# A change to a kernel

A Trainium2 kernel in Tile. Each change is traced through the code before it is run; then its result is given, and at the end why.

## The inputs

From the reference program:

~~~python
D_MODEL = 1024
BATCH = 1
SEQ = 1024
DEPTH = 1
DEC_BATCH = 8
DEC_SEQ = 8
PAST_LEN = 8192
PAGE_SIZE = 128
MIX_WIDTH = D_MODEL // 2
HEAD_SIZE = 64
N_HEADS = MIX_WIDTH // HEAD_SIZE
D_DECAY_LORA = 64
D_AAA_LORA = 64
D_MV_LORA = 32
D_GATE_LORA = 128
POOL_WIDTH = D_MODEL // 2
POOL_WINDOWS = (2, 4, 8, 16)
N_POOL_GROUPS = len(POOL_WINDOWS)
POOL_GROUP = POOL_WIDTH // N_POOL_GROUPS
POOL_BUF = max(POOL_WINDOWS) - 1
D_FF = 4 * D_MODEL
N_BRANCHES = 2
RWKV_COLS = 3 * MIX_WIDTH + D_DECAY_LORA + D_AAA_LORA + D_GATE_LORA
IN_COLS = RWKV_COLS + POOL_WIDTH + N_BRANCHES * D_MODEL
RWKV_SPLITS = (MIX_WIDTH, 2 * MIX_WIDTH, 3 * MIX_WIDTH,
               3 * MIX_WIDTH + D_DECAY_LORA, 3 * MIX_WIDTH + D_DECAY_LORA + D_AAA_LORA)
NORM_EPS = 1e-6
GN_EPS = 64e-5
kernel_name = "rwkv7_pool_gated_hybrid_step"
V_NAMES = ("v0", "v1", "v2")
~~~

The reference program's inputs, by name, type and shape:

~~~text
x_prompt: float32 [1, 1024, 1024]
x_sample: float32 [8, 8, 1024]
state_shift: float32 [1, 8, 1792]
state_pool: float32 [1, 8, 15, 512]
state_wkv: float32 [1, 8, 8, 64, 64]
c_prompt: float32 [1, 1024]
c_sample: float32 [8, 1024]
w_ada_mix: float32 [1, 1024, 3072]
b_ada_mix: float32 [1, 3072]
norm_mix: float32 [1, 1024]
w_in: float32 [1, 1024, 4352]
mu_shift: float32 [1, 1792]
w0: float32 [1, 512]
w2: float32 [1, 64, 512]
a0: float32 [1, 512]
a2: float32 [1, 64, 512]
g2: float32 [1, 128, 512]
v0: float32 [0, 512]
v1: float32 [0, 512, 32]
v2: float32 [0, 32, 512]
k_k: float32 [1, 512]
k_a: float32 [1, 512]
r_k: float32 [1, 8, 64]
ln_w: float32 [1, 512]
ln_b: float32 [1, 512]
pool_w: float32 [1, 4, 128, 128]
pool_scale: float32 [1, 512]
w_br_rwkv: float32 [1, 512, 1024]
w_br_pool: float32 [1, 512, 1024]
w_out: float32 [1, 1024, 1024]
w_ada_mlp: float32 [1, 1024, 3072]
b_ada_mlp: float32 [1, 3072]
norm_mlp: float32 [1, 1024]
w_ff1: float32 [1, 1024, 4096]
w_ff2: float32 [1, 4096, 1024]
norm_final: float32 [1024]
~~~

## The kernel

This version passes the check below. Parts that the changes do not touch are left out, as marked.

~~~python
import math
from contextlib import ExitStack
import numpy as np
import concourse.bass as bass
import concourse.tile as tile
from concourse import mybir
F32 = mybir.dt.float32
F32R = mybir.dt.float32r
BF16 = mybir.dt.bfloat16
AF = mybir.ActivationFunctionType
ALU = mybir.AluOpType
AX = mybir.AxisListType
PSUM = bass.MemoryType.PSUM
DRAM = bass.MemoryType.DRAM
P = 128
# ... lines 16 to 19 left out
NT = NPR + NSEQ * TS
# ... lines 21 to 28 left out
for _name, _w in (("mu", 14), ("w0", 4), ("a0", 4), ("k_k", 4), ("k_a", 4), ("r_k", 4), ("ln_w", 4), ("ln_b", 4),
                  ("pool_scale", 4), ("norm_mix", 8), ("norm_mlp", 8), ("norm_final", 8), ("b_mix", 24), ("b_mlp", 24)):
# ... lines 31 to 65 left out
class Pace:
    def __init__(self):
        self.t = 0.0
    def run(self, back, fore=(), until=lambda: False):
        live = {i: 0.0 for i in range(len(fore))}
        busy = True
        while (live or busy) and not until():
# ... lines 73 to 92 left out
        self.halves, self.begin, self.chunks, self.tags, self.after, self.xs = halves, begin, chunks or CH, tags, after, xs
class Unit:
    def __init__(self, w, go, after=None):
        self.w, self.go, self.after = w, go, after
class K:
    def __init__(self, tc, io):
        self.tc, self.nc, self.io = tc, tc.nc, io
# ... lines 100 to 105 left out
        self.done = set()
        self.p2 = None
    def nm(self, s):
        self.n += 1
        return f"{s}_{self.n}"
# ... lines 111 to 129 left out
    def weights(self, src, keep=None):
# ... lines 131 to 133 left out
        wp, x = (self.p2, "x") if self.deep and n % 4 > 1 else (self.wp, "")
        raw = self.wp.tile([P, 512], F32, tag="wraw", bufs=WB[0], name=self.nm("wraw"))
        nc.sync.dma_start(raw, src)
        hi = wp.tile([P, 512], F32R, tag="whi" + x, bufs=WB[1], name=self.nm("whi"))
        lo = wp.tile([P, 512], F32R, tag="wlo" + x, bufs=WB[1], name=self.nm("wlo"))
        nc.scalar.activation(hi, raw, AF.Copy)
        (nc.gpsimd if n % 2 and n >= self.solo else nc.vector).tensor_tensor(lo, raw, hi.bitcast(F32), op=ALU.subtract)
# ... lines 141 to 144 left out
    def split(self, t, src):
        nc = self.nc
        raw = self.wp.tile([P, 512], F32, tag="wraw", bufs=WB[0], name=self.nm("wraw"))
        nc.sync.dma_start(raw, src)
        hi, lo = t[:, 0:512], t[:, 512:1024]
        nc.scalar.activation(hi, raw, AF.Copy)
        nc.vector.tensor_tensor(lo, raw, hi.bitcast(F32), op=ALU.subtract)
        return [(hi[:, q * 128:(q + 1) * 128], lo[:, q * 128:(q + 1) * 128]) for q in range(4)]
    def weights_again(self, src):
        n = self.nw
        self.nw += 1
        wp, x = (self.p2, "x") if n % 4 > 1 else (self.wp, "")
        hi = wp.tile([P, 512], F32R, tag="whi" + x, bufs=WB[1], name=self.nm("whi"))
        lo = wp.tile([P, 512], F32R, tag="wlo" + x, bufs=WB[1], name=self.nm("wlo"))
# ... lines 159 to 165 left out
    def ps(self, tag):
        return self.pp.tile([P, 512], F32, tag=tag, bufs=self.pb[tag], name=self.nm(tag))
    def stream(self, jobs, order=None):
        flat = order or [(j, h) for j in jobs for h in range(len(j.halves) if isinstance(j, Job) else 1)]
        heavy = [k for k, (j, h, *qs) in enumerate(flat) if isinstance(j, Unit) or isinstance(j, Job) and (not qs or qs[0] == 0)]
        W = {}
        def load():
            if heavy:
                j, h = flat[heavy.pop(0)][:2]
# ... lines 175 to 179 left out
    def products(self, flat, W, load):
        for j, h, *qs in flat:
            if isinstance(j, Unit):
                yield from j.go(W.pop((id(j), h)))
# ... lines 184 to 187 left out
            if not isinstance(j, Job):
                yield from j()
                continue
            if h == 0 and (not qs or qs[0] == 0):
                j.consume = j.begin()
                j.pss = [self.ps(t) for _, t in zip(j.chunks, j.tags)]
# ... lines 194 to 198 left out
            for q in qs or range(4):
                for (c0, n), ps in zip(j.chunks, j.pss):
# ... lines 201 to 206 left out
            if h == last:
                for (c0, n), ps in zip(j.chunks, j.pss):
# ... lines 209 to 211 left out
    def row(self, pool, tag, bufs, dt=F32, w=NT):
        return pool.tile([P, w], dt, tag=tag, bufs=bufs, name=self.nm(tag))
    def wt(self):
        return self.row(self.p1, "wt", 5)
    def ada_load(self):
        nc = self.nc
        c = self.cp.tile([P, 8, 9], F32, name="cT")
        nc.scalar.dma_start(c, self.io["cT"])
# ... lines 220 to 225 left out
    def ada_part(self, name, g, tile_of, sb, dst, bias, blocks, gap, turn=2000, lead=0):
        nc = self.nc
        ps = self.ps("wc")
        for k2 in range(4):
            ws = []
            for i in range(2):
                ws.append(tile_of())
                if not isinstance(gap, tuple):
                    nc.sync.dma_start(ws[i], self.io[name][2 * k2 + i, g])
            yield gap[k2] if isinstance(gap, tuple) else gap if k2 else gap + lead
            for i in range(2):
                for h in range(2):
                    q = 64 * i + 32 * h
                    self.mm(ps[q:q + 32, :], self.sT[:, 2 * k2 + i, :], ws[i][:, h * 512:(h + 1) * 512], start=k2 == 0, stop=k2 == 3, tile_position=(0, q))
        nc.scalar.activation(sb, ps, AF.Copy)
        yield turn
        po = self.ps("wc")
        for i in range(4):
            self.mm(po[:, i * 18:(i + 1) * 18], sb[:, i * 128:(i + 1) * 128], self.kc("sel"), start=True, stop=True)
        b0, step = blocks[0], blocks[1] - blocks[0]
        pick = lambda t: t.rearrange("p (g h b) q -> p g h b q", h=2, b=4)[:, b0 // 8] if step == 4 else t.rearrange("p (h b) q -> p h b q", b=8)[:, 0:2, b0:b0 + 4]
        bb = pick(self.part[:, PC[bias]:PC[bias] + 24].unsqueeze(2))
        nc.vector.tensor_tensor(pick(dst), po[:, :72].rearrange("p (b h q) -> p h b q", h=2, q=9), bb.to_broadcast([P, 2, 4, 9]), op=ALU.add)
# ... lines 249 to 254 left out
    def stats(self, po, t, blocks, first, last):
        for i, b in enumerate(blocks):
            m = len(blocks) if first and i == 0 else 1
            self.mm(po[:, i:i + m], t[:, b:b + 128], self.kc("one0")[:, :m], start=first and i == 0, stop=last and i == len(blocks) - 1)
    def rms(self, po, col, blocks, out, pool):
        nc = self.nc
        k = len(blocks)
        r = self.cp.tile([P, 16], F32, tag="rt", bufs=2, name=self.nm("rt"))[:, :k]
        nc.scalar.activation(r, po[:, col:col + k], AF.Sqrt, bias=self.eps[:, 0:1], scale=1.0 / D)
        nc.vector.reciprocal(r, r)
        R = self.row(pool, "R", 1, w=(5 if pool is self.p2 else 9) * 128).rearrange("p (b j) -> p b j", j=128)
        nc.vector.tensor_copy(R[:, :k, :], r.unsqueeze(2).to_broadcast([P, k, 128]))
        yield 2000
        for i in range(0, k, 4):
            m = min(4, k - i)
            ps = self.ps("wc")
            for j in range(m):
                self.tr(ps[:, j * 128:(j + 1) * 128], R[:, i + j, :], self.kc("ident"))
            for j in range(m):
# ... lines 274 to 276 left out
                while a > 0 and blocks[i + a - 1] == blocks[i + a] - 128:
# ... lines 278 to 294 left out
    def start(self, st, order):
        nc, io = self.nc, self.io
        self.am = self.cp.tile([P, 24, 9], F32, name="am")
        g = self.cp.tile([P, 8, 9], F32, name="g1")
        aw = lambda: st.tile([P, 1024], F32, tag="aw", bufs=8, name=self.nm("aw"))
        asb = st.tile([P, 512], F32, name="asb")
        smp = st.tile([P, 8, 64], F32, name="smp")
        nc.scalar.dma_start(smp, io["xT"][:, :, NPR:NT].rearrange("k p n -> p k n"))
        blocks = self.blocks(0, NT)
        po = self.ps("w")
        rt = self.cp.tile([P, 16], F32, tag="rt", bufs=2, name=self.nm("rt"))
# ... lines 306 to 308 left out
        for kb in range(8):
            x = self.row(st, "x", 8)
            nc.sync.dma_start(x, io["xT"][kb])
            xs.append(x)
            sq = self.row(st, "sq", 3)
# ... lines 314 to 318 left out
        ws = []
        def load(i):
            for k in range(8):
                ws.append(aw())
                nc.sync.dma_start(ws[-1], io["w_ada_mix"][k, i])
# ... lines 324 to 326 left out
        rb = self.row(st, "rb", 1)
        pr, sa = slice(0, NPR), slice(NPR, NT)
        def part(i, gaps, turn):
            yield from self.ada_part("w_ada_mix", i, lambda: ws.pop(0), asb, self.am, "b_mix", (4 * i, 8 + 4 * i), gaps, turn)
# ... lines 331 to 337 left out
            for kb in range(4 * i, 4 * i + 4):
                x, h, hi, lo, sh = xs[kb], self.row(st, "h", 2)[:, pr], self.hh[kb], self.hl[kb], self.am[:, kb, 0:1]
# ... lines 340 to 346 left out
        def rest():
            yield from part(1, (0, 0, 3000, 1500), 1500)
            self.done.add("h")
        self.pace.run(back, [rest()], lambda: "h" in self.done)
        return back
    def w_in(self, b):
        return [self.io["w_in"][b][:, h * 512:(h + 1) * 512] for h in range(2)]
    def hx_rows(self):
        return self.hh, self.hl
    def px(self):
        return self.row(self.pxp, "px", 2, w=PXW)
    def rwkv_cols(self, b, act=None, tags=("mm", "mm", "mm")):
# ... lines 359 to 372 left out
        def after():
# ... lines 374 to 376 left out
            d = self.row(self.pxp, "d", 1, w=PXW)
            s = self.pxp.tile([P, 64], F32, tag="ds", bufs=1, name=self.nm("ds"))
# ... lines 379 to 389 left out
            self.done.add(("X", b))
# ... lines 391 to 397 left out
        return Job(self.w_in(b), begin, after=lambda: nc.sync.dma_start(dst, S["th"][:, :NT]), xs=self.hx_rows)
    def pool_cols(self, g):
        nc = self.nc
        S = {}
        def begin():
# ... lines 403 to 405 left out
            nc.sync.dma_start(ev[:, :, 0:15], self.io["spool"][:, g])
# ... lines 407 to 413 left out
        def after():
            px, ext = S["px"], S["ext"]
            ev = ext.rearrange("p (q t) -> p q t", t=23)
            pn = self.pxp.tile([P, 9, 15], F32, tag="pn", bufs=1, name=self.nm("pn"))
            nc.gpsimd.tensor_copy(pn[:, 0, :], px[:, NPR:NPR + 15])
            nc.gpsimd.tensor_copy(pn[:, 1:9, :], ev[:, :, 8:23])
            nc.sync.dma_start(self.io["o_np"][:, g], pn)
            W = NPR + 15
            A, B = self.row(self.pxp, "d", 1, w=PXW), self.px()
# ... lines 423 to 431 left out
            zf = self.pxp.tile([P, 16], F32, tag="zf", bufs=1, name=self.nm("zf"))
            zs = self.pxp.tile([P, 64], F32, tag="ds", bufs=1, name=self.nm("ds"))
# ... lines 434 to 442 left out
            self.done.add(("pool", g))
        return Job(self.w_in(14 + g), begin, after=after, xs=self.hx_rows)
    def psm(self):
        return self.pxp.tile([P, 184], F32, tag="psm", bufs=3, name=self.nm("psm"))
    def pools(self):
        nc = self.nc
        self.pl = {}
        for g in range(4):
            plw = self.pxp.tile([P, P], F32, tag="plw", bufs=1, name=self.nm("plw"))
            nc.sync.dma_start(plw, self.io["pool_w"][:, g * 128:(g + 1) * 128])
            yield lambda: ("pool", g) in self.done
# ... lines 454 to 467 left out
            self.done.add(("op", g))
    def front(self, f):
        nc, io = self.nc, self.io
        fs = slice(f * 128, (f + 1) * 128)
        X = lambda b: lambda: ("X", b) in self.done
        w2a2 = self.sm.tile([P, P], F32, tag="sw", bufs=2, name=self.nm("sw"))
        nc.sync.dma_start(w2a2, io["w2a2"][:, fs])
# ... lines 475 to 500 left out
        e = self.row(self.p1, "e", 1, w=1112)
# ... lines 502 to 505 left out
        end = self.sm.tile([P, 24], F32, tag="end", bufs=2, name=self.nm("end"))
        bk = self.p1.tile([P, NC, 2, 64], F32, tag="bk", bufs=1, name=self.nm("bk"))
        if f:
            yield lambda: ("c", f - 1, 0) in self.done
        for c0, n in FH:
# ... lines 511 to 524 left out
            for h, hs in enumerate(HB):
# ... lines 526 to 538 left out
    def ra(self, d, u):
# ... lines 540 to 542 left out
        ra = self.p1.tile([P, C, 2, 64], F32, tag=f"ra{C}", bufs=2 if u < 2 else 1, name=self.nm("ra"))
# ... lines 544 to 550 left out
    def scores(self, f, d):
        d["ad"], d["ao"] = self.iv(), self.sm.tile([P, 16, 32], F32, tag="ao", bufs=1, name=self.nm("ao"))
        self.nc.gpsimd.memset(d["ad"][:, NC:32, :], 0.0)
        yield from self.unit(f, d, 0)
        yield from self.bonus(f, d)
        yield from self.unit(f, d, 2)
        yield from self.unit(f, d, 1)
# ... lines 558 to 565 left out
    def unit(self, f, d, u):
# ... lines 567 to 572 left out
        if u == 1 and f:
            yield lambda: ("c", f - 1, 1) in self.done
        if u:
            self.ra(d, u)
        tl = lambda tag, shape, n=2: self.p1.tile([P, C] + shape, F32, tag=f"{tag}{C}", bufs=n if prompt else 1, name=self.nm(tag))
# ... lines 578 to 586 left out
        for a in range(0, C, 4):
# ... lines 588 to 591 left out
            for i in range(m):
                for hs, ps in zip(HB, pss):
                    self.mm(ps[:, i * 128:(i + 1) * 128], bk[hs, c0 + a + i, :, :].rearrange("p s j -> p (s j)"),
                            ra[hs, a + i, :, :].rearrange("p s j -> p (s j)"), start=True, stop=True)
            for h, (hs, ps) in enumerate(zip(HB, pss)):
# ... lines 597 to 617 left out
        for i in range(C):
            for h, hs in enumerate(HB):
                c, os = c0 + i, HB[1 - h]
                self.mm(ps[hs, i * 64:(i + 1) * 64], v[hs, c * 64:(c + 1) * 64], ident[hs, hs], start=True, stop=True)
        if prompt:
            for i in range(C):
                for h, hs in enumerate(HB):
                    os = HB[1 - h]
                    self.mm(pa[os, i * 64:(i + 1) * 64], ra[hs, i, 1, :], ident[hs, hs], start=True, stop=True, tile_position=(hs.start, os.start))
        for h, hs in enumerate(HB):
            nc.scalar.activation(uv[hs, :, h, :], cut(ps[hs, :C * 64]), AF.Copy)
        if prompt:
            nc.vector.tensor_copy(Q["at"], cut(pa))
# ... lines 631 to 638 left out
        if prompt:
            yield 800
            ps = self.ps("w")
            for i in range(C):
                for h, hs in enumerate(HB):
                    os = HB[1 - h]
                    self.mm(ps[os, i * 64:(i + 1) * 64], ak[hs, i, :], uv[hs, i, h, :], start=True, stop=True, tile_position=(hs.start, os.start))
            for h, os in enumerate((HB[1], HB[0])):
# ... lines 647 to 650 left out
        slots = lambda t: t.rearrange("p m (s t) -> p t (m s)", t=16)
# ... lines 652 to 659 left out
        at, prod, tt = layer(self.hv()), self.hv(), self.tt
# ... lines 661 to 687 left out
        at = lambda ps, g, c: ps[g, c * 32:(c + 1) * 32]
# ... lines 689 to 732 left out
    def affine(self, f, d):
        nc, z = self.nc, d["z"]
        def first(u):
# ... lines 736 to 738 left out
            for i in range(8):
                for h, os in enumerate((HB[1], HB[0])):
# ... lines 741 to 745 left out
        def second(u):
# ... lines 747 to 749 left out
            for i in range(8):
                for h, hs in enumerate(HB):
# ... lines 752 to 754 left out
            for a, ps in enumerate(pss):
# ... lines 756 to 759 left out
        for u in range(2):
# ... lines 761 to 763 left out
            self.done.add(("s", f, u))
            yield 2500
    def chain(self, f, d):
# ... lines 767 to 769 left out
        for u in range(2):
            yield lambda: ("s", f, u) in self.done
# ... lines 772 to 775 left out
            for ps, w, x in ((pn, ab[:, :, :, 64:128], uv), (py, uv, ab[:, :, :, 0:64])):
                for i in range(8):
                    for h, hs in enumerate(HB):
                        self.mm(ps[hs, i * 64:(i + 1) * 64], w[:, i, h, :], x[:, i, h, :], start=i == 0, stop=False, skip_group_check=True)
            for i in range(8):
                c = 8 * u + i
                at = slice(i * 64, (i + 1) * 64)
                S1 = self.sm.tile([P, 64], F32, tag="S", bufs=3, name=self.nm("S"))
# ... lines 784 to 796 left out
            else:
                for a in (0, 256):
                    y = self.sm.tile([P, 256], F32, tag="y", bufs=1, name=self.nm("y"))
                    nc.scalar.activation(y, py[:, a:a + 256], AF.Copy)
                    nc.sync.dma_start(self.d_y[f][:, us][:, a:a + 256], y)
            self.done.add(("c", f, u))
        nc.scalar.dma_start(self.io["o_wp"][f], S)
        self.done.add(("c", f))
    def sample(self, f, d):
# ... lines 806 to 811 left out
        nc.scalar.dma_start(s0, self.io["s0"][f])
        qm = self.kc("qm")
        um = iv()
        x, x2 = (sm.tile([P, 64], F32, tag="xs", bufs=2, name=self.nm("x")) for _ in range(2))
        yield 3000
        px = self.ps("w")
        for h, hs in enumerate(HB):
# ... lines 819 to 821 left out
        for h, hs in enumerate(HB):
# ... lines 823 to 834 left out
        for h, os in enumerate((HB[1], HB[0])):
            nc.scalar.activation(uv[os, 0, h, :], px[os, 0:64], AF.Copy)
        yield 2500
        py = self.ps("w")
        for h, hs in enumerate(HB):
# ... lines 840 to 844 left out
        else:
            y = sm.tile([P, 64], F32, tag="ys", bufs=1, name=self.nm("y"))
# ... lines 847 to 849 left out
        for h in range(2):
# ... lines 851 to 853 left out
            ums.append(um)
        yield 4500
        pn = self.ps("w")
        for h, hs in enumerate(HB):
# ... lines 858 to 860 left out
        nc.scalar.dma_start(self.io["o_ws"][f], s0)
    def post(self, f):
# ... lines 863 to 870 left out
        g2 = self.sm.tile([P, P], F32, tag="sw", bufs=2, name=self.nm("sw"))
        nc.sync.dma_start(g2, self.io["g2"][:, fs])
# ... lines 873 to 898 left out
        if last:
            for i, (c0, n) in enumerate(CH):
                yield lambda: ("c", 3, min(i, 1)) in self.done
                yield 1500
                yield from piece(c0, n)
            yield lambda: "op" in self.done
            for i in range(2):
                self.orr[i][3] = self.row(self.hx, "hx", 16, F32R)
# ... lines 907 to 911 left out
        else:
            live = [[piece(c0, n), self.pace.t + 700 * i] for i, (c0, n) in enumerate(CH)]
            while live:
# ... lines 915 to 923 left out
            hi, lo = self.row(self.p1, "wt", 5, F32R), self.row(self.p1, "wt", 5, F32R)
# ... lines 925 to 928 left out
        self.done.add(("or", f))
    def heads(self):
        for f in range(4):
            if f > 0:
                yield from self.both(self.front(f), self.sample(f - 1, self.ds[f - 1]))
            else:
                yield from self.front(f)
            d = self.cur
            yield from self.scores(f, d)
# ... lines 938 to 941 left out
            def main():
                yield from self.inverse(d)
                yield from self.level(d)
                yield from self.affine(f, d)
            yield from self.both(main(), fill)
        yield from self.sample(3, d)
        yield from self.post(3)
    def ada_fill(self):
        wt = lambda: self.wt()[:, :1024]
        asb = self.wt()[:, :512]
        yield from self.ada_part("w_ada_mix", 2, wt, asb, self.am, "b_mix", (16, 20), 5000)
    def both(self, a, fill):
        pace = self.pace
        live = [[a, pace.t], [fill, pace.t]]
        while live:
# ... lines 957 to 967 left out
    def chains(self):
        for f in range(4):
            yield lambda: f in self.ds
            yield from self.chain(f, self.ds[f])
    def run(self):
        tc, nc, io = self.tc, self.nc, self.io
        with ExitStack() as ctx:
            self.cp = ctx.enter_context(tc.tile_pool(name="cp", bufs=1))
            self.wp = ctx.enter_context(tc.tile_pool(name="wp", bufs=2))
            self.hx = ctx.enter_context(tc.tile_pool(name="hx", bufs=1))
# ... lines 978 to 986 left out
            nc.gpsimd.dma_start(self.part, io["par"])
            self.kct = self.cp.tile([P, NKC], F32, name="kct")
            nc.gpsimd.dma_start(self.kct, io["kc"])
            self.eps = self.cp.tile([P, 3], F32, name="eps")
            for i, v in enumerate((NORM_EPS, KK_EPS, GN_EPS)):
                nc.gpsimd.memset(self.eps[:, i:i + 1], v)
            self.hp = self.cp.tile([P, 16], F32, name="hp")
            for i, nme in enumerate(("w0", "a0", "k_a")):
# ... lines 995 to 997 left out
            nc.gpsimd.dma_start(self.sst, io["sst"])
            self.ns = self.cp.tile([P, 14, 9], F32, name="ns")
            self.aq = self.cp.tile([P, 24, 9], F32, name="aq")
            self.ada_load()
            self.hh, self.hl = [], []
            for _ in range(8):
                self.hh.append(self.row(self.hx, "hx", 16, F32R))
                self.hl.append(self.row(self.hx, "hx", 16, F32R))
            with tc.manual_schedule(engines={mybir.EngineType.PE}):
                with ExitStack() as c1:
                    self.phase1(c1)
                self.p2 = ctx.enter_context(tc.tile_pool(name="p2", bufs=1, reuse_waits="tile"))
                self.deep = True
                self.phase2()
    def iv(self):
        return self.p1.tile([P, 32, 32], F32, tag="iv", bufs=2, name=self.nm("iv"))
    def hv(self):
        return self.p1.tile([P, 512], F32, tag="hv", bufs=3, name=self.nm("hv"))
    def phase1(self, ctx):
        tc, nc, io = self.tc, self.nc, self.io
# ... lines 1018 to 1033 left out
        with ExitStack() as cs:
            st = cs.enter_context(tc.tile_pool(name="st", bufs=1))
# ... lines 1036 to 1039 left out
        self.kscan = sm.tile([P, NT], BF16, name="kscan")
        nc.gpsimd.memset(self.kscan, 1.0)
        nc.gpsimd.memset(self.kscan[:, 0:NPR:64], 0.0)
        nc.gpsimd.memset(self.kscan[:, NPR:NT:8], 0.0)
        self.tt = sm.tile([P, 2, 16, 16], F32, name="tt")
        self.z = sm.tile([P, NC, 64], F32, name="z")
        for t in (self.tt, self.z):
            nc.gpsimd.memset(t, 0.0)
        for b in range(2):
            nc.gpsimd.memset(self.tt[:, b].rearrange("p t j -> p (t j)")[:, 0:256:17], 1.0)
        self.ds = {}
        self.orr = [[None] * 4 for _ in range(2)]
        self.pace.run(back, [self.chains(), self.heads(), self.pools(), self.or_rows()])
        nc.scalar.dma_start(io["o_ns"], self.ns)
    def op_load(self):
        nc = self.nc
        self.op = [[], []]
        while any(("op", g) not in self.done for g in range(4)):
            yield "idle"
        for j in range(4):
            for i in range(2):
                t = self.row(self.hx, "hx", 16, F32R)
                nc.sync.dma_start(t.bitcast(F32), self.d_op[i][j])
                self.op[i].append(t)
        self.done.add("op")
        yield
    def or_rows(self):
        yield lambda: "op" in self.done
        for j in range(3):
            yield lambda: ("or", j) in self.done
            for i in range(2):
                t = self.orr[i][j] = self.row(self.hx, "hx", 16, F32R)
                self.nc.sync.dma_start(t.bitcast(F32), self.d_or[i][j])
    def op_job(self, m):
        nc = self.nc
        S = {}
        def begin():
            th = S["th"] = self.px() if m % 3 < 2 else self.row(self.pxp, "d", 1, w=PXW)
            nc.scalar.dma_start(th[:, :NT], self.d_th[8 + m])
            return lambda c0, n, ps: nc.vector.scalar_tensor_tensor(th[:, c0:c0 + n], th[:, c0:c0 + n], 1.0, ps[:, :n], op0=ALU.add, op1=ALU.mult)
        return Job([self.io["w_br"][m][:, 512:1024]], begin, after=lambda: nc.sync.dma_start(self.d_th[8 + m], S["th"][:, :NT]), xs=lambda: self.op)
    def ring(self):
        n = self.nw
        self.nw += 1
        wp, x = (self.p2, "x") if n % 4 > 1 else (self.wp, "")
        return [wp.tile([P, 512], F32R, tag=t + x, bufs=WB[1], name=self.nm(t)) for t in ("whi", "wlo")]
    def pair(self, src, hi, lo, eng=None):
        self.nc.scalar.activation(hi, src, AF.Copy)
        (eng or self.nc.vector).tensor_tensor(lo, src, hi.bitcast(F32), op=ALU.subtract)
        return [(hi[:, q * 128:(q + 1) * 128], lo[:, q * 128:(q + 1) * 128]) for q in range(4)]
    def phase2(self):
        nc, io, p = self.nc, self.io, self.p2
        T = lambda dt=F32: self.row(p, "t", 4, dt)
        HX = lambda dt=F32R: self.row(self.hx, "hx", 16, dt)
        MG = lambda dt=F32R: self.row(p, "mg", 16, dt)
        HID = lambda: self.row(p, "hid", 4)
        TG = ("mm", "mm", "w")
        H2 = (slice(0, HALF), slice(HALF, NT))
        L, R = H2
        orr = self.orr
        mg = [[], []]
        def behind(x):
            nc.gpsimd.tensor_copy(x[:, 0:1], self.mark[:, 0:1])
# ... lines 1103 to 1113 stand in the diff
                t, S["u"] = T(), T()
                S["t"] = t
                nc.scalar.dma_start(t, self.d_th[m])
                nc.scalar.dma_start(S["u"], self.d_th[8 + m])
                return lambda c0, n, ps: nc.vector.scalar_tensor_tensor(t[:, c0:c0 + n], t[:, c0:c0 + n], 1.0, ps[:, :n], op0=ALU.add, op1=ALU.mult)
            def after():
                t = S["t"]
                nc.gpsimd.tensor_tensor(t, t, S["u"], op=ALU.add)
                pr = [MG(), MG()]
                for x, s in zip(pr, H2):
                    nc.scalar.activation(x[:, L], t[:, s], AF.Copy)
                    nc.vector.tensor_tensor(x[:, R], t[:, s], x[:, L].bitcast(F32), op=ALU.subtract)
# ... lines 1126 to 1134 stand in the diff
        g2 = self.cp.tile([P, 8, 9], F32, name="g2")
        self.xr = []
        nc.vector.tensor_scalar(gt, self.am[:, 16:24, :], 0.5, None, op0=ALU.mult)
        kept = {}
        again = (4, 5, 6, 7, 0, 1, 2, 3)
        def out_half(m, i, h):
            src, put = io["w_out"][m][:, h * 512:(h + 1) * 512], self.d_w[2 * (m % 4) + h]
            if i:
                return kept[m, h] if m > 3 else self.weights_again(put)
            if m < 4:
                return self.weights(src, put)
            kept[m, h] = self.split(HX(), src)
            return kept[m, h]
# ... lines 1148 to 1153 stand in the diff
        B11, B21, B22, T1, T2, T3, T4 = range(7)
        X = [[None] * 4 for _ in range(7)]
        def operand(o, j, src, new):
            x = X[o][j] = new()
            self.nc.scalar.activation(x[:, L], src, AF.Copy)
            nc.vector.tensor_tensor(x[:, R], src, x[:, L].bitcast(F32), op=ALU.subtract)
        def norm2():
            yield lambda: "ada" in self.done
            self.mod_scale(g2, self.aq, "norm_mlp")
            for i in range(2):
                po = self.ps("wc")
                w0, w1 = T(), T()
                acc, rb = w0[:, L], w0[:, R]
                bl = self.blocks(0, HALF)
                for n, m in enumerate(again if i else range(8)):
                    yield lambda: ("out", m, i) in self.done
                    t = w1[:, H2[n % 2]] if n else acc
                    nc.scalar.activation(t, self.xr[m][:, H2[i]], AF.Square)
                    if 0 < n < 7:
                        nc.vector.tensor_tensor(acc, acc, t, op=ALU.add)
                    if n > 5:
                        yield 3500
                        self.stats(po, acc if n == 6 else t, bl, n == 6, n == 7)
                yield from self.rms(po, 0, bl, rb, p)
                for kb in (range(8) if i == 0 else (0, 4, 1, 5, 2, 6, 3, 7)):
                    x, sh = self.xr[kb][:, H2[i]], self.aq[:, kb, 0:1]
                    if i == 0:
                        nc.vector.scalar_tensor_tensor(x, x, g2[:, kb, 0:1], rb, op0=ALU.mult, op1=ALU.mult)
                        nc.scalar.activation(x, x, AF.Identity, bias=sh)
                        operand(B11 if kb < 4 else B21, kb % 4, x, MG)
                        yield 1000
                        continue
                    nc.vector.tensor_tensor(x, x, rb, op=ALU.mult)
                    self.modulate(x, x, g2, self.aq, kb, HALF, HALF, HALF)
                    yield 1000
                    if kb < 4:
                        continue
                    j = kb - 4
                    b11, b12 = (self.xr[j][:, s] for s in H2)
                    b21, b22 = (self.xr[kb][:, s] for s in H2)
                    nc.vector.tensor_tensor(b11, b12, b11, op=ALU.subtract)
                    nc.vector.tensor_tensor(b12, b22, b12, op=ALU.subtract)
                    operand(T1, j, b11, HX)
                    operand(B22, j, b22, HX)
                    yield 1500
                    nc.vector.tensor_tensor(b22, b22, b11, op=ALU.subtract)
                    operand(T3, j, b12, MG)
                    operand(T2, j, b22, HX)
                    yield 1500
                    nc.vector.tensor_tensor(b21, b21, b22, op=ALU.subtract)
                    operand(T4, j, b21, MG)
                    yield 1500
                self.done.add(("h2", i))
        half = lambda ps: ps[:, :HALF // 2]
        cs = [slice(c, c + n) for c, n in Q2]
        def go(xs, banks, start, stop):
            def run(w):
                pss = banks()
                ops = xs() if callable(xs) else xs
                for q in range(4):
                    for ps, c in zip(pss, cs):
                        h = slice(c.start + HALF, c.stop + HALF)
                        self.mm3(half(ps), w[q], ops[q][:, c], ops[q][:, h], start and q == 0, stop and q == 3, skip_group_check=True)
                        yield
            return run
        def ff1_pair(j, early=False, rest=False):
# ... lines 1220 to 1222 left out
            wf = io["w_ff1"]
            sw = lambda: p.tile([P, 512], F32, tag="sw", bufs=3, name=self.nm("sw"))
            def raws():
                r1, r2 = HID(), HID()
                nc.sync.dma_start(r1[:, :1024], wf[j])
                nc.sync.dma_start(r2[:, :1024], wf[16 + j])
                S["r"] = [r1[:, 0:512], r1[:, 512:1024], r2[:, 0:512], r2[:, 512:1024]]
            def w(i):
                def f():
                    if early:
                        if i == 1:
                            r = HID()
                            nc.sync.dma_start(r[:, :1024], wf[j])
# ... lines 1236 to 1240 left out
                    if i in (5, 6) and "s1" not in S:
                        S["s1"] = sw()
                        nc.vector.tensor_tensor(S["s1"], a21, a22, op=ALU.add)
                    if i == 6:
                        S["s2"] = sw()
# ... lines 1246 to 1259 left out
            def copy(k, dst):
                for ps, c in zip(A[k], cs):
                    nc.scalar.activation(dst[:, c], half(ps), AF.Copy)
            def add(k, dst, x):
                for ps, c in zip(A[k], cs):
                    nc.vector.tensor_tensor(dst[:, c], half(ps), x[:, c], op=ALU.add)
            def sq(t):
                nc.vector.scalar_tensor_tensor(t, t, 0.0, t, op0=ALU.max, op1=ALU.mult)
            def relu(k, dst):
                for ps, c in zip(A[k], cs):
# ... lines 1270 to 1279 left out
            def a2():
                if early:
                    relu("a", S["t"][:, R])
                    nc.sync.dma_start(b11, S["t"][:, R])
# ... lines 1284 to 1289 left out
            def a5():
                copy("c", S["s"][:, R])
# ... lines 1292 to 1296 left out
                    copy("a", u)
            def a3():
                if "o1" not in S:
                    S["o1"] = HX(F32)
                o = S["o1"]
                add("c", o[:, R], S["u"][:, L])
                sq(o[:, R])
            def a7():
                u, s5 = S["u"][:, R], S["s"][:, R]
                if rest:
                    add("a", u, S["s"][:, L])
                else:
                    copy("a", u)
                o = S["o2"] = HX(F32)
                nc.vector.tensor_tensor(o[:, R], u, s5, op=ALU.add)
                sq(o[:, R])
                put(B22, o[:, R])
            def ts():
                o1, o2 = S["o1"], S["o2"]
                o3, o4 = S["o3"], S["o4"] = HX(F32), HX(F32)
                nc.vector.tensor_tensor(o3[:, R], o2[:, R], o1[:, R], op=ALU.subtract)
                put(T3, o3[:, R])
                nc.vector.tensor_tensor(o3[:, L], o1[:, R], o1[:, L], op=ALU.subtract)
                put(T1, o3[:, L])
                nc.vector.tensor_tensor(o4[:, L], o2[:, R], o3[:, L], op=ALU.subtract)
                put(T2, o4[:, L])
            def a4():
                o2, o4 = S["o2"], S["o4"]
                if rest:
                    add("a", o2[:, L], S["s"][:, L])
                    sq(o2[:, L])
                else:
                    relu("a", o2[:, L])
                put(B21, o2[:, L])
                nc.vector.tensor_tensor(o4[:, R], o2[:, L], o4[:, L], op=ALU.subtract)
                put(T4, o4[:, R])
            def w6():
                S["s"], S["u"], S["o1"] = T(), T(), HX(F32)
                nc.sync.dma_start(S["s"][:, L], s1)
                nc.sync.dma_start(S["o1"][:, L], b11)
                return w(6)()
            def a3r():
                a3()
                ts()
            xs = lambda o: lambda: X[o]
            U = lambda i, k, o, start, stop, after, wf=None: Unit(wf or w(i), go(xs(o), banks(k), start, stop), after)
            if early:
                return [U(1, "a", B11, True, False, a1), U(2, "a", B21, False, True, a2)]
            if rest:
                return [U(6, "a", T2, True, False, a6, w6), U(5, "c", T1, True, False, a5), U(7, "a", T3, False, False, a7),
                        U(3, "c", B22, False, True, a3r), U(4, "a", T4, False, True, a4)]
            return [U(1, "a", B11, True, False, a1), U(5, "c", T1, True, False, a5), U(6, "a", T2, False, False, a6), U(3, "c", B22, False, True, a3),
                    U(7, "a", T3, False, False, a7), U(2, "b", B21, True, True, a2), U(4, "a", T4, False, True, a4)]
        xo, S1, keep = {}, {}, {}
        stages = [(5, T1), (3, B22), (1, B11), (6, T2), (7, T3), (4, T4), (2, B21)]
        def ff2_x(n, g, new):
            o = stages[n][1]
            raw = [T(), T()]
            xo[n, g] = []
            for r in range(2):
                nc.sync.dma_start(raw[r], self.d_t[o][2 * g + r])
            for q in range(4):
                x, src = new(), raw[q // 2][:, H2[q % 2]]
# ... lines 1360 to 1374 stand in the diff
                    s = S1[g, m // 2][:, m % 2 * 512:m % 2 * 512 + 512]
                    nc.vector.tensor_tensor(s, a, b, op=ALU.add)
                    a = s
                elif i in (3, 6):
                    s = S1[g, m // 2][:, m % 2 * 512:m % 2 * 512 + 512]
                    if i == 3:
                        nc.vector.tensor_tensor(a, a, b, op=ALU.add)
                        nc.vector.tensor_tensor(a, a, s, op=ALU.subtract)
                    else:
                        nc.vector.tensor_tensor(a, s, a, op=ALU.subtract)
                elif i == 7:
                    nc.vector.tensor_tensor(a, a, b, op=ALU.subtract)
                if into:
                    t = into()
                    return self.pair(a, t[:, 0:512], t[:, 512:1024])
                return self.pair(a, *self.ring())
            return f
        ACC = {}
        dest = {5: [(0, R, 4)], 3: [(0, R, 0)], 1: [(0, L, 0)], 6: [(0, R, 0)], 7: [(0, R, 4)], 4: [(0, L, 4)]}
        def add_to(m, s, pss):
            res = self.residual(self.xr[m], self.aq[:, 16 + m, :])
            for ps, (c, n) in zip(pss, Q2):
                res(s.start + c, n, ps)
        def ff2_unit(n, g, m):
            i = stages[n][0]
            chain = i in (3, 6, 7, 4)
            def banks():
                if g == 0 and not chain:
                    ACC[m] = [self.ps(("mm", "mm", "w", "wc")[m]) for _ in cs]
                return ACC[m]
            def after():
                if n < 2 and g == 1:
                    k = m + 4 * (n == 0)
                    self.xr[k] = HX(F32)
                    nc.sync.dma_start(self.xr[k], self.d_x[k])
                if m == 0:
                    if g < 3:
                        ff2_x(n, g + 1, HX)
                    elif n < 5:
                        ff2_x(n + 1, 0, HX)
                    if n == 5:
                        ff2_x(6, g, MG)
                if g == 3:
                    for _, s, r in dest[i]:
                        add_to(m + r, s, ACC[m])
                    if i in (7, 4):
                        self.done.add(("x", m + dest[i][0][2], dest[i][0][1].start))
                if g == 3 and m == 3 and n == 4:
                    self.done.add(("x", "R"))
            return Unit(ff2_w(i, g, m), go(lambda: xo[n, g], banks, g == 0 and not chain, g == 3 and i in (3, 4)), after)
        def last_units():
            out = []
            for ci, (c0, n) in enumerate(FCH[1:]):
                for m in range(4):
                    for g in range(4):
                        def run(w, ci=ci, c0=c0, n=n, m=m, g=g):
                            if g == 0:
                                ACC["l", ci, m] = self.ps("mm")
                            ps = ACC["l", ci, m][:, :n]
                            for q in range(4):
                                x = xo[6, g][q]
                                self.mm3(ps, w[q], x[:, c0:c0 + n], x[:, HALF + c0:HALF + c0 + n], g == 0 and q == 0, g == 3 and q == 3)
                                yield
                        def after(ci=ci, c0=c0, n=n, m=m, g=g):
                            if g == 3:
                                self.residual(self.xr[m], self.aq[:, 16 + m, :])(c0, n, ACC["l", ci, m])
                                self.done.add(("ff", m, ci))
                        def wt(ci=ci, m=m, g=g):
                            if m < 2:
                                return ff2_w(2, g, m)()
                            if ci == 0:
                                keep[m, g] = ff2_w(2, g, m, HX)()
                            return keep[m, g]
                        out.append((Unit(wt, run, after), 0))
            return out
        def norm3():
            for gi, (c0, n) in enumerate(FCH):
                ci = gi - 1
                bl = self.blocks(0, n)
                po = self.ps("wc")
                w0, w1 = T(), T()
                acc, rb = w0[:, :n], w0[:, HALF:HALF + n]
                order = (4, 5, 6, 7, 0, 1, 2, 3)
                for k, m in enumerate(order):
                    if gi == 0:
                        yield lambda: ("x", "R") in self.done
                    elif m > 3:
                        yield lambda: ("x", m, 0) in self.done
                    else:
                        yield lambda: ("ff", m, ci) in self.done
                    t = w1[:, H2[k % 2]][:, :n] if k else acc
                    nc.scalar.activation(t, self.xr[m][:, c0:c0 + n], AF.Square)
                    if 0 < k < 7:
                        nc.vector.tensor_tensor(acc, acc, t, op=ALU.add)
                    if k > 5:
# ... lines 1470 to 1475 stand in the diff
                    x = self.xr[m][:, c0:c0 + n]
                    if m in (3, 7) and gi == 2:
                        nc.gpsimd.tensor_tensor(x, x, rb, op=ALU.mult)
                        nc.scalar.activation(x, x, AF.Copy, scale=self.par("norm_final", m))
# ... lines 1480 to 1485 stand in the diff
                    yield "idle"
            return g
        def mark(k):
            def g():
                self.done.add(k)
                yield
            return g
        U = lambda j: [(j, h) for h in range(len(j.halves))]
        order = []
        for m in range(8):
            order += U(or_job(m))
        for i in range(2):
            for m in again if i else range(8):
                order += U(out_job(m, i))
        order += [(wait(("h2", 0)), 0)]
        for j in range(0, NE, 2):
            order += [(u, 0) for us in zip(ff1_pair(j, early=True), ff1_pair(j + 1, early=True)) for u in us]
        order += [(wait(("h2", 1)), 0)]
        for j in range(NE):
            order += [(u, 0) for u in ff1_pair(j, rest=True)]
        for j in range(NE, 16):
            us = ff1_pair(j)
            if j == 15:
                was = us[1].after
                us[1].after = lambda: (was(), ff2_x(0, 0, HX))
            order += [(u, 0) for u in us]
        for n in range(6):
            order += [(ff2_unit(n, g, m), 0) for g in range(4) for m in range(4)]
        order += [(mark("last"), 0)] + last_units()
        self.pace.run(self.stream(None, order), [norm2(), ada(), norm3()])
    def residual(self, x, gt):
        nc = self.nc
        def consume(c0, n, ps):
            m = min(n, NPR - c0)
            nc.vector.scalar_tensor_tensor(x[:, c0:c0 + m], ps[:, :m], gt[:, 0:1], x[:, c0:c0 + m], op0=ALU.mult, op1=ALU.add)
            if m < n:
                t = self.cp.tile([P, 64], F32, tag="rs", bufs=2, name=self.nm("rs"))
                nc.vector.tensor_tensor(t.rearrange("p (q t) -> p q t", t=8), ps[:, m:n].rearrange("p (q t) -> p q t", t=8),
                                        gt[:, 1:9].unsqueeze(2).to_broadcast([P, 8, 8]), op=ALU.mult)
                nc.gpsimd.tensor_tensor(x[:, NPR:NT], x[:, NPR:NT], t, op=ALU.add)
        return consume
HALF = NT // 2
Q2 = [(0, HALF // 2), (HALF // 2, HALF // 2)]
def col(x, c0, n):
    if isinstance(x, (tuple, list)):
        return x[0][:, c0:c0 + n] if c0 < HALF else x[1][:, c0 - HALF:c0 - HALF + n]
    return x[:, c0:c0 + n]
def cut(t):
    return t.rearrange("p (c j) -> p c j", j=64)
def cut32(t):
    return t.rearrange("p (c j) -> p c j", j=32)
def cut8(t):
    return t.rearrange("p (c j) -> p c j", j=8)
HB = (slice(0, 64), slice(64, 128))
PXW = 1097
NC = 17
FH = [(0, 512), (512, 576)]
FP = [(0, 512), (512, 288), (800, 288)]
LS = (2300, 2300, 2300, 1500)
WB = (2, 2)
NE = 10
FCH = [(HALF, HALF), (0, 288), (288, 256)]
_OUTS = [("o_y", (8, P, NT)), ("o_ns", (P, 14, 9)), ("o_np", (P, 4, 9, 15)), ("o_wp", (4, P, 64)), ("o_ws", (4, P, 512))]
def _pack(a):
# ... lines 1550 to 1554 left out
    rows = [a["mu_shift"], a["w0"], a["a0"], a["k_k"], a["k_a"], a["r_k"], a["ln_w"], a["ln_b"], a["pool_scale"],
            a["norm_mix"], a["norm_mlp"], a["norm_final"], a["b_ada_mix"], a["b_ada_mlp"]]
    par = np.concatenate([r.reshape(-1, P) for r in rows])
    br = np.concatenate([a["w_br_rwkv"][0], a["w_br_pool"][0]])
    ff2 = a["w_ff2"][0].reshape(8, 4, P, 4, 2, P).transpose(0, 3, 2, 4, 1, 5).reshape(8, 4, P, 1024)
    return {
        "xT": c(x.T.reshape(8, P, NT)),
# ... lines 1562 to 1566 left out
        "w_ada_mlp": c(a["w_ada_mlp"][0].reshape(8, P, 3, 1024).transpose(0, 2, 1, 3)),
# ... lines 1568 to 1571 left out
        "w_ff2": c(ff2),
# ... lines 1573 to 1579 left out
def _unpack(o):
# ... lines 1581 to 1584 left out
    wp = o["o_wp"].reshape(8, 64, 64).transpose(0, 2, 1)
    ws = o["o_ws"].reshape(8, 64, 8, 64).transpose(2, 0, 3, 1)
    return (c(y[:NPR])[None], c(y[NPR:]).reshape(NSEQ, TS, D), c(ns[:1])[None], c(npl[:1])[None], c(wp)[None, None],
            c(ns[1:])[None], c(npl[1:])[None], c(ws)[None])
def build(arrays):
    import concourse.bacc as _bacc
    nc = _bacc.Bacc("TRN2", target_bir_lowering=False, num_devices=1)
    io = {}
    for name, a in arrays.items():
        io[name] = nc.dram_tensor(f"in_{name}", a.shape, mybir.dt.from_np(a.dtype), kind="ExternalInput").ap()
    for name, shape in _OUTS:
        io[name] = nc.dram_tensor(name, shape, F32, kind="ExternalOutput").ap()
    with tile.TileContext(nc, schedule_with_timeline_sim=True) as tc:
        K(tc, io).run()
    return nc
def kernel(**inputs):
    from concourse.bass_utils import run_bass_kernel_spmd as _run
# ... lines 1602 to 1605 left out
~~~

## The check

Each version is built for the chip and then run in the instruction-level simulator with its race detector on. The run must end, and the outputs must be finite and agree with the reference within bounds. A version can fail by a data race, a semaphore race, a deadlock, NaN or inf, wrong values, a read of memory that it has not written, or a refusal by the build. The simulator fills memory that was never written with NaN and refuses most reads of bytes that still belong to an earlier tile. Tile gives a tile its slot at its first write; tiles of one tag take their slots in the order in which the code first writes them, while other ready work may be reordered; a deadlock over slots is found when the kernel is built.

## Change 1, to the kernel above

~~~diff
--- before.py
+++ after.py
@@ -1103,11 +1103,16 @@
             return x
         def ada():
             asb = self.row(p, "R", 1, w=5 * 128)[:, :512]
-            yield lambda: ("or_job", 1) in self.done
+            yield lambda: ("or_job", 3) in self.done
             for g in range(3):
                 ws = lambda: HID()[:, :1024]
-                yield from self.ada_part("w_ada_mlp", g, ws if g else lambda: behind(ws()), asb, self.aq, "b_mlp", (8 * g, 8 * g + 4), 7000, 3000)
-            self.done.add("ada")
+                yield from self.ada_part("w_ada_mlp", g, ws if g else lambda: behind(ws()), asb, self.aq, "b_mlp", (8 * g, 8 * g + 4), 9000, 3000)
+                if g == 1:
+                    self.done.add("ada")
+        def rows(m):
+            x = HX(F32)
+            self.xr.append(x)
+            nc.scalar.dma_start(behind(x), io["xT"][m])
         def or_job(m):
             S = {}
             def begin():
@@ -1126,9 +1131,8 @@
                 mg[0].append([x[:, L] for x in pr])
                 mg[1].append([x[:, R] for x in pr])
                 self.mark = t
-                x = HX(F32)
-                self.xr.append(x)
-                nc.scalar.dma_start(behind(x), io["xT"][m])
+                if m > 3:
+                    rows(m - 4)
                 self.done.add(("or_job", m))
             return Job([io["w_br"][m][:, 0:512]], begin, after=after, xs=lambda: orr, tags=TG)
         gt = self.cp.tile([P, 8, 9], F32, name="gt1")
@@ -1148,6 +1152,9 @@
         def out_job(m, i):
             def after():
                 nc.sync.dma_start(self.d_x[m][:, H2[i]], self.xr[m][:, H2[i]])
+                if i == 0 and m < 4:
+                    self.mark = self.xr[m]
+                    rows(4 + m)
                 self.done.add(("out", m, i))
             return Job([lambda h=h: out_half(m, i, h) for h in range(2)], lambda: self.residual(self.xr[m], gt[:, m, :]),
                        [(HALF * i + c, n) for c, n in Q2], ("mm", "mm"), after, lambda: mg)
@@ -1360,15 +1367,28 @@
                 nc.scalar.activation(x[:, L], src, AF.Copy)
                 nc.vector.tensor_tensor(x[:, R], src, x[:, L].bitcast(F32), op=ALU.subtract)
                 xo[n, g].append(x)
+        units = [(n, g, m) for n in range(6) for g in range(4) for m in range(4)]
+        raw, asked = {}, []
+        def ask(i, g, m, new):
+            wf = io["w_ff2"]
+            tile_of = lambda k, r: wf[g + 4 * k, (m + 4 * r) // 2][:, m % 2 * 512:m % 2 * 512 + 512]
+            r = new()
+            need = {5: ((0, 1), (1, 1)), 3: ((0, 0), (1, 0)), 1: ((0, 0),), 6: ((0, 0),), 7: ((0, 0), (0, 1)), 4: ((1, 1),), 2: ((1, 0),)}[i]
+            for t, (k, rr) in zip((r[:, 0:512], r[:, 512:1024]), need):
+                nc.sync.dma_start(t, tile_of(k, rr))
+            return r[:, 0:512], r[:, 512:1024]
+        def ahead(u):
+            upto = min(units.index(u) + 5, len(units))
+            while len(asked) < upto:
+                v = units[len(asked)]
+                k = len(asked)
+                raw[v] = ask(stages[v[0]][0], *v[1:], (lambda: MG(F32)) if k > 5 and k % 2 and v[0] < 5 else HID)
+                asked.append(v)
+            return raw.pop(u)
         def ff2_w(i, g, m, into=None):
             def f():
-                wf = io["w_ff2"]
-                tile_of = lambda k, r: wf[g + 4 * k, (m + 4 * r) // 2][:, m % 2 * 512:m % 2 * 512 + 512]
-                r = HID()
-                a, b = r[:, 0:512], r[:, 512:1024]
-                need = {5: ((0, 1), (1, 1)), 3: ((0, 0), (1, 0)), 1: ((0, 0),), 6: ((0, 0),), 7: ((0, 0), (0, 1)), 4: ((1, 1),), 2: ((1, 0),)}[i]
-                for t, (k, rr) in zip((a, b), need):
-                    nc.sync.dma_start(t, tile_of(k, rr))
+                u = ([n for n, x in enumerate(stages) if x[0] == i][0], g, m)
+                a, b = ahead(u) if u in units else ask(i, g, m, HID)
                 if i == 5:
                     if (g, m // 2) not in S1:
                         S1[g, m // 2] = MG(F32)
@@ -1470,6 +1490,7 @@
                         yield 6000 if gi == 1 else 2500
                         if k == 6 and gi == 0:
                             yield lambda: ("last" in self.done)
+                            yield 4500
                         self.stats(po, acc if k == 6 else t, bl, k == 6, k == 7)
                 yield from self.rms(po, 0, bl, rb, p)
                 for m in (3, 7, 0, 1, 2, 4, 5, 6):
@@ -1480,6 +1501,8 @@
                     else:
                         nc.vector.scalar_tensor_tensor(x, x, self.par("norm_final", m), rb, op0=ALU.mult, op1=ALU.mult)
                     nc.sync.dma_start(io["o_y"][m][:, c0:c0 + n], x)
+                    if gi < 2:
+                        yield 1200
         def wait(k):
             def g():
                 while k not in self.done:
~~~

### Trace

1. The diff, hunk by hunk.
 - `ada`: the gate moves from `("or_job", 1)` to `("or_job", 3)`, the gap goes from 7000 to 9000, and `self.done.add("ada")` moves inside the loop, at `g == 1`. It touches `asb` (pool `p`, tag `R`, one buffer), `HID`, PSUM tag `wc` and `self.aq`.
 - New `rows(m)`: an `hx` tile, appended to `self.xr`, loaded behind `self.mark`.
 - `or_job.after`: rows 0..3 are now taken at jobs 4..7.
 - `out_job.after`: for `i == 0 and m < 4`, `self.mark` becomes `self.xr[m]`, and row 4+m is taken.
 - `ff2_w`: raw weights are asked up to five units ahead, in `HID` or `MG(F32)` tiles.
 - `norm3`: extra yields of 4500 and 1200.

2. Rows: does the list index match? Jobs 4, 5, 6, 7 append xr[0..3]. Then `order` runs `out_job(m, 0)` for m = 0..7, and its `after` for m = 0, 1, 2, 3 appends xr[4..7]. `begin` of `out_job(4, 0)` evaluates `self.xr[m]` with m = 4, already appended at `out_job(0, 0)`. The last, xr[7], is appended after job 3 and first used by job 7. The indices agree.

3. Does `behind(x)` read a live mark? In or jobs the mark is `t`, one of two `T()` tiles per job in a ring of four. Job m+2 would take its slot, but `after` of m+1 has moved the mark by then. After job 7 it remains t7 until `out_job(0, 0)` sets it to xr[0], which has just been written by `residual`. `norm2` is the next taker of `T`, and it waits for `"ada"`, set after all `behind` calls of g = 0. The copy is GpSimd, SBUF to SBUF, which is legal. The mark closes.

4. Slots of `hx`: sixteen. `op` holds eight, `orr` eight. Rows 0..3 come at or jobs 4..7, reusing `op` slots; `kept` takes eight for m = 4..7 and rows 4..7 take four. The total is 4 + 4 + 8 = 16 once `orr` is released at or job 7. The interleaving of `kept` and rows changes but the count does not.

5. The early `"ada"`: which columns of `aq` does `norm2` read? It uses `self.aq[:, kb, 0:1]` for kb 0..7 as the shift, written by g = 0, and `mod_scale(g2, self.aq, "norm_mlp")`, whose body is left out; the gate is `self.aq[:, 16 + m, :]`, used only in `add_to` and `last_units`. That leaves columns 8..15, from g = 1, for the scale. The gate columns 16..23 come from g = 2, and their readers come after all of ff1, far beyond one more ada part. The values are there in time.

6. What else did the old position of `add("ada")` order? `asb = self.row(p, "R", 1, w=5 * 128)[:, :512]` is one tile used by all three parts, in `nc.scalar.activation(sb, ps, AF.Copy)` and then in the four `self.mm(po..., sb[...], self.kc("sel"), ...)`. `norm2` calls `self.rms(po, 0, bl, rb, p)`, and `rms` takes `R = self.row(pool, "R", 1, w=(5 if pool is self.p2 else 9) * 128)`. Here `p = self.p2`, so this is the same pool, the same tag and one buffer. Before, all accesses to `asb` were emitted before `"ada"`, so R followed a finished tile. Now part g = 2 still has a write and four matmul reads of `asb` to come after `"ada"`.

7. Can `rms` be emitted before part 2's accesses? After g = 1 the `ada` generator enters part 2: it yields 9000 + 3000, then 9000 three times, then writes `asb`, yields 2000 and reads it. That is 39000 to the write and 41000 to the last read. `norm2`, once its `out` waits hold, yields 3500 at n = 6 and 3500 at n = 7, then reaches `rms`: 7000 in all. So R precedes unless the eight `("out", m, 0)` marks come about 32000 or more after `"ada"`.

8. Are they that late? From `or_job` 3, parts 0 and 1 take 2 × 41000 = 82000. In that time or jobs 4..7 and out jobs 0..7 run, twelve in all. An or job is 4 q × 3 products × 1088 columns = 13056 columns; an out job for one half is 8 × 3 × 544 = 13056. At the 2.4 GHz column rate of the Trainium skill's tensor engine page that is about 5.4 µs each, so 12 × 5.4 = 65 µs. If the pace counts nanoseconds, all outs are done before 82000 and `norm2` reaches `rms` near 89000, while part 2 writes `asb` near 121000. The body of `Pace.run` is left out, so the unit is inferred. Were it array cycles, 12 × 13056 = 157000 would exceed 123000 and the overlap would vanish. The spacing fits nanoseconds: under cycles, moving `"ada"` earlier would gain nothing.

9. What follows from the overlap? R's first write, `nc.vector.tensor_copy(R[:, :k, :], ...)`, needs the only `R` slot, which `asb` releases after all its accessors, the part 2 matmuls included. The PE is under `tc.manual_schedule`, so it keeps the emitted order. `rms` emits `self.tr(ps..., R[:, i + j, :], ...)` after one `yield 2000`, ahead of part 2's `sel` matmuls. The transposes wait for R, R waits for the release of `asb`, and that waits for matmuls queued behind the transposes. This is a cycle.

10. `ff2` prefetch: the first call asks units 0..4 into four `HID` slots, so the fifth unit's DMAs wait for unit 0's raw tile, which `pair` and the S1 addition read without a later sync DMA of their own. Each later trip asks one more; k = 7 is the first `MG`. `units.index(u) + 5` follows the emission order n, g, m, and every key is popped once. For i = 2, `u` has n = 6 and is not in `units`, so `ask` is direct. At n = 5 no `MG` raw is taken, leaving those slots to `ff2_x(6, g, MG)`. For i = 1, 6, 4 only half `a` is loaded, and `b` is not read there. This closes on the printed lines.

11. `norm3`: the added yields move emission only; `x` was written before its DMA, and the following groups use other columns.

12. Weighing: rows, marks, gate columns and the prefetch close. The single `R` slot shared by `asb` and `rms` no longer has `"ada"` ordering it. On the estimated pace the PE queue and the slot wait for each other, which the build should find as a deadlock. The uncertainty is the unseen unit of the pace.

Verdict before the run: it deadlocks (chance of passing: 27 in 100).

### Result

The version deadlocked.

~~~text
DeadlockException: Deadlock detected!
Tile whi_1334_10122 (needed by I-10124, InstDMACopy from kernel.py::160) is waiting for a slot of tag 'whi' of pool 'wp' (bufs=2); all of that tag's slots are held by whi_1303_9919, whi_1310_9969.
Tile wlo_1335_10123 (needed by I-10125, InstDMACopy from kernel.py::160) is waiting for a slot of tag 'wlo' of pool 'wp' (bufs=2); all of that tag's slots are held by wlo_1304_9920, wlo_1311_9970.
Tile whi_1343_10196 (needed by I-10198, InstDMACopy from kernel.py::160) is waiting for a slot of tag 'whix' of pool 'p2' (bufs=2); all of that tag's slots are held by whi_1318_10020, whi_1326_10076.
Tile wlo_1344_10197 (needed by I-10199, InstDMACopy from kernel.py::160) is waiting for a slot of tag 'wlox' of pool 'p2' (bufs=2); all of that tag's slots are held by wlo_1319_10021, wlo_1327_10077.
Tile R_1302_9914 (needed by I-9915, InstTensorCopy from kernel.py::266) is waiting for a slot of tag 'R' of pool 'p2' (bufs=1); all of that tag's slots are held by R_1131_8651.
Tile hid_1341_10192 (needed by I-10193, InstDMACopy from kernel.py::234) is waiting for a slot of tag 'hid' of pool 'p2' (bufs=4); all of that tag's slots are held by hid_1305_9933, hid_1306_9935, hid_1323_10067, hid_1324_10069.
If the tiles on a line above must be live at the same time, raise bufs= for their tag or give some of them another tag.
  line 1626, in kernel: nc = build(arrays)
  line 1620, in build: with tile.TileContext(nc, schedule_with_timeline_sim=True) as tc:
~~~

## Trying a fix

Steps 6 to 9 found this: R_1302_9914 at line 266 is the broadcast in `rms`, and its holder R_1131_8651 fits `asb`, kept alive by part 2. The `whi`, `wlo` and `hid` lines are likely work stalled behind the transposes. `asb` needs storage outside tag `R`; `HID` offers it without another tag.

~~~diff
--- before.py
+++ after.py
@@ -1103,9 +1103,8 @@
             return x
         def ada():
-            asb = self.row(p, "R", 1, w=5 * 128)[:, :512]
             yield lambda: ("or_job", 3) in self.done
             for g in range(3):
                 ws = lambda: HID()[:, :1024]
-                yield from self.ada_part("w_ada_mlp", g, ws if g else lambda: behind(ws()), asb, self.aq, "b_mlp", (8 * g, 8 * g + 4), 9000, 3000)
+                yield from self.ada_part("w_ada_mlp", g, ws if g else lambda: behind(ws()), HID()[:, :512], self.aq, "b_mlp", (8 * g, 8 * g + 4), 9000, 3000)
                 if g == 1:
                     self.done.add("ada")
~~~

Each part writes its own `hid` tile after its eight weight tiles, whose matmuls are already emitted, and frees it with its four `sel` matmuls. `R` then serves only `rms`, so the cycle is gone and no tag is added. The new risk is part 2 meeting the first ff1 raw tiles in the four `hid` slots; a hidden fault in the `ff2` prefetch is also possible. Eight out jobs before ff1 make the first unlikely, so passing is favoured. Chance of passing: 73 in 100.

The patched version passed the check.

The patched version built and passed, though it was not run on a chip. The patch cures the fault: `"ada"` is still set at `g == 1`, and no order is added for `norm2`. It gives up one of four `hid` slots from each part's write of `sb` in `ada_part` until its `sel` matmuls. Of "Eight out jobs before ff1": `order` lists sixteen; eight follow those that `norm2` first waits for. How far ahead `load` asks for the first ff1 raw tiles stands in left-out lines. The row and prefetch hunks were run only together.

## Why change 1 failed

A slot is released only after all accessors of its tile, including those emitted after another tile has asked for that slot. PE follows emitted order under `tc.manual_schedule(engines={mybir.EngineType.PE})`, so a tile may not wait for its slot on matmuls that stand behind that tile's own reader on PE. In the kernel before the change, `"ada"` was set after the loop, so every `asb` access was emitted before `norm2` passed its gate.

On a chip. The build stops while the instructions are being ordered, so no program exists and nothing reaches a chip.

The trace in hindsight. Steps 6 and 9 decided it.

Step 10 is false in "Each later trip asks one more; k = 7 is the first `MG`": for the last four of the 96 units `upto` is capped by `len(units)`, so the last four trips ask nothing. The first `MG` at k = 7 is right. The same step lets `pair` read unit 0's raw tile, but for `i == 5` the code sets `a = s`, so only the addition reads the raw tile and `pair` reads the sum. Step 1's "up to five units ahead" counts the unit itself: `upto` is exclusive, so the furthest unit asked is four ahead.

Step 7 misreads the call: by position the 3000 is `turn`, not `lead`. A part therefore yields 9000 four times, writes `asb` at 36000 and reads it after 3000 more, at 39000. The margin of about 32000 in step 7 becomes 29000. In step 8 two parts thus take 78000 and three 117000, not 82000 and 123000, which leaves the argument standing.

Step 8's pace unit was inferred without the left-out body of `Pace.run`, and its job times assume one column per cycle at 2.4 GHz; the result settles only that `rms` was emitted while `asb` still held the slot. Step 5 inferred from the left-out `mod_scale` that columns 8 to 15 are the scale; the patched version, which keeps the early `"ada"`, bears out in the simulator that the values are there in time.

To carry over. When a done flag is set earlier, list every tile its remaining producer still uses, and check whether the consumer now released takes a slot of the same tag, above all with one buffer and a manually ordered PE queue.
